# A change to a kernel

A Trainium2 kernel in Tile. Each change is traced through the code before it is run; then its result is given, and at the end why.

## The inputs

From the reference program:

~~~python
D_MODEL = 2048
BATCH = 1
SEQ = 256
DEPTH = 2
POOL_WINDOWS = (2, 4, 8, 16)
N_POOL_GROUPS = len(POOL_WINDOWS)
POOL_GROUP_DIM = D_MODEL // N_POOL_GROUPS
HEAD_DIM = 128
N_HEADS = D_MODEL // HEAD_DIM
DILATED_BRANCHES = ((128, 1), (512, 4), (2048, 16))
ATTN_BLOCK = 128
D_FF = 128 * ((8 * D_MODEL // 3 + 127) // 128)
CONV_WIDTH = 3
N_A_LAYERS = DEPTH // 2
N_B_LAYERS = DEPTH - N_A_LAYERS
DEEPNORM_ALPHA = (2.0 * DEPTH) ** 0.25
DEEPNORM_BETA = (8.0 * DEPTH) ** -0.25
LN_EPS = 1e-5
NEG_INF = -1e30
kernel_name = "yoco_pool_dilated_attn_convffn_deepnorm"
_drawn_inputs = setup_inputs
def setup_inputs(seed: int = 0) -> dict:
    key = jax.random.key(seed)
    ks = jax.random.split(key, 20)
    f32 = jnp.float32
    D, G, C, F = D_MODEL, N_POOL_GROUPS, POOL_GROUP_DIM, D_FF
    def nrm(k, shape, scale):
        return jax.random.normal(k, shape, f32) * scale
    return {
        "x": nrm(ks[0], (BATCH, SEQ, D), 1.0),
        "pool_w_in": nrm(ks[1], (N_A_LAYERS, D, D), D ** -0.5),
        "pool_w_grp": nrm(ks[2], (N_A_LAYERS, G, C, C), C ** -0.5),
        "pool_scale": 1.0 + nrm(ks[3], (N_A_LAYERS, D), 0.1),
        "pool_w_out": nrm(ks[4], (N_A_LAYERS, D, D), D ** -0.5 * DEEPNORM_BETA),
        "attn_w_q": nrm(ks[5], (N_B_LAYERS, D, D), D ** -0.5),
        "attn_w_o": nrm(ks[6], (N_B_LAYERS, D, D), D ** -0.5 * DEEPNORM_BETA),
        "shared_w_k": nrm(ks[7], (D, D), D ** -0.5),
        "shared_w_v": nrm(ks[8], (D, D), D ** -0.5 * DEEPNORM_BETA),
        "ffn_w_up": nrm(ks[9], (DEPTH, D, 2 * F), D ** -0.5 * DEEPNORM_BETA),
        "ffn_conv_w": nrm(ks[10], (DEPTH, CONV_WIDTH, 2 * F), CONV_WIDTH ** -0.5),
        "ffn_conv_b": nrm(ks[11], (DEPTH, 2 * F), 0.02),
        "ffn_w_down": nrm(ks[12], (DEPTH, F, D), F ** -0.5 * DEEPNORM_BETA),
        "ln1_g": 1.0 + nrm(ks[13], (DEPTH, D), 0.02),
        "ln1_b": nrm(ks[14], (DEPTH, D), 0.02),
        "ln2_g": 1.0 + nrm(ks[15], (DEPTH, D), 0.02),
        "ln2_b": nrm(ks[16], (DEPTH, D), 0.02),
    }
def setup_inputs(seed=0):
    import zlib
    import numpy as np
    out = dict(_drawn_inputs(seed))
    spreads = {}
    factors = {'ffn_conv_b': 8.0}
    for name, (base, spread) in spreads.items():
        noise = np.random.default_rng([zlib.crc32(name.encode()), seed]).standard_normal(out[name].shape)
        drawn = base * np.exp(spread * noise) if base else spread * noise
        out[name] = __import__('jax').numpy.asarray(drawn.astype(out[name].dtype))
    for name, factor in factors.items():
        out[name] = (out[name] * factor).astype(out[name].dtype)
    return out
~~~

## The kernel

This version passes the check below.

~~~python
import math
from contextlib import ExitStack
import concourse.bass as bass
import concourse.tile as tile
from concourse import mybir
from concourse._compat import with_exitstack
from concourse.masks import make_identity
F32 = mybir.dt.float32
F32R = mybir.dt.float32r
I32 = mybir.dt.int32
AF = mybir.ActivationFunctionType
OP = mybir.AluOpType
AX = mybir.AxisListType
D = 2048
T = 256
P = 128
NQ = 4
FF = 5504
NF = FF // P
ALPHA = 4.0 ** 0.25
EPS = 1e-5
SP_AHEAD = 3
LD_AHEAD = 5
NEG = -1e30
@with_exitstack
def trunk(ctx: ExitStack, tc: tile.TileContext, x, pool_w_in, pool_w_grp, pool_scale, pool_w_out,
          attn_w_q, attn_w_o, shared_w_k, shared_w_v, ffn_w_up, ffn_conv_w, ffn_conv_b, ffn_w_down,
          ln1_g, ln1_b, ln2_g, ln2_b, out):
    nc = tc.nc
    V, A, PE = nc.vector, nc.scalar, nc.tensor
    ctx.enter_context(tc.manual_schedule())
    const = ctx.enter_context(tc.tile_pool(name="const", bufs=1))
    rawp = ctx.enter_context(tc.tile_pool(name="rawp", bufs=2))
    wp = ctx.enter_context(tc.tile_pool(name="wp", bufs=SP_AHEAD + 1))
    xcp = ctx.enter_context(tc.tile_pool(name="xcp", bufs=7))
    hp = ctx.enter_context(tc.tile_pool(name="hp", bufs=5))
    lnp = ctx.enter_context(tc.tile_pool(name="lnp", bufs=1))
    psp = ctx.enter_context(tc.tile_pool(name="psp", bufs=8, space=bass.MemoryType.PSUM))
    def bank(nm):
        return psp.tile([P, 512], F32, name=nm, tag="ps")
    units = []
    state = {"loaded": 0, "split": 0, "done": 0}
    raw, wh, wl = {}, {}, {}
    pending = []
    def pieces(i, nk):
        return [slice(k, k + 1) for k in range(nk)] if i < 3 else [slice(0, nk)]
    def do_load(i):
        src = units[i][0]
        nk, n = src.shape[0] // P, src.shape[1]
        raw[i] = rawp.tile([P, nk, n], F32, name=f"raw{i}", tag="raw")
        rows = src.rearrange("(k p) n -> p k n", p=P)
        for s in pieces(i, nk):
            nc.sync.dma_start(raw[i][:, s], rows[:, s])
    def do_split(i):
        r = raw.pop(i)
        shape = [P, r.shape[1], r.shape[2]]
        wh[i] = wp.tile(shape, F32R, name=f"wh{i}", tag="wh")
        wl[i] = wp.tile(shape, F32R, name=f"wl{i}", tag="wl")
        for s in pieces(i, r.shape[1]):
            A.copy(wh[i][:, s], r[:, s])
            V.tensor_tensor(wl[i][:, s], r[:, s], wh[i][:, s].bitcast(F32), OP.subtract)
    def ahead(i):
        while state["loaded"] < min(len(units), i + LD_AHEAD + 1):
            do_load(state["loaded"])
            state["loaded"] += 1
        n = min(i, SP_AHEAD)
        while state["split"] < min(len(units), i + n + 1):
            do_split(state["split"])
            state["split"] += 1
    def later(n, fn):
        if n == 0:
            fn()
        else:
            pending.append([n, fn])
    def run_units(upto):
        while state["done"] < upto:
            i = state["done"]
            ahead(i)
            _, mm, post = units[i]
            mm(wh.pop(i), wl.pop(i))
            ready = [p for p in pending if p[0] <= 1]
            rest = [p for p in pending if p[0] > 1]
            for p in rest:
                p[0] -= 1
            pending[:] = rest
            for p in ready:
                p[1]()
            if post is not None:
                post()
            state["done"] += 1
    XW = T + 2
    def mm_quad(xq, ps, first, last, mode, mid):
        def go(h, l):
            nk, nb = h.shape[1], h.shape[2] // P
            order = [(k, m) for k in range(nk) for m in range(nb)]
            if last:
                order = [(k, m) for m in range(nb) for k in range(nk)]
            if first:
                for m in range(nb):
                    ps.append(bank("acc"))
            q = xq()
            n = XW if mode == "x" else T
            for i, (k, m) in enumerate(order):
                c = slice(m * P, (m + 1) * P)
                st, sp = first and k == 0, last and k == nk - 1
                if mode == "ab":
                    PE.matmul(ps[m], h[:, k, c], q[:, k, :, :T], start=st, stop=False)
                    PE.matmul(ps[m][:, :T], l[:, k, c], q[:, k, 0, :T], start=False, stop=sp)
                else:
                    PE.matmul(ps[m][:, :n], h[:, k, c], q[:, k, 0, :n], start=st, stop=False)
                    PE.matmul(ps[m][:, :n], h[:, k, c], q[:, k, 1, :n], start=False, stop=False)
                    PE.matmul(ps[m][:, :n], l[:, k, c], q[:, k, 0, :n], start=False, stop=sp)
                if mid is not None and i == 7:
                    mid()
        return go
    def group(w, r0s, c0, ncol, xqs, post, mode="ab", mids=()):
        ps = []
        for j, (r0, nr) in enumerate(r0s):
            last = j == len(r0s) - 1
            units.append((w[r0:r0 + nr, c0:c0 + ncol],
                          mm_quad(xqs[j], ps, j == 0, last, mode, mids[j] if j < len(mids) else None),
                          (lambda: post(ps)) if last else None))
    def group_tm(w, r0s, c0, ncol, xqs, post, apart=False):
        ps, held = [], []
        def go_t(h, l, q, t, j):
            nk = h.shape[1]
            s = slice(t * P, t * P + P)
            for k in range(nk):
                xh, xl = q[:, k, 0, s], q[:, k, 1, s]
                PE.matmul(ps[t], xh, h[:, k, :], start=j == 0 and k == 0, stop=False)
                PE.matmul(ps[t], xh, l[:, k, :], start=False, stop=False)
                PE.matmul(ps[t], xl, h[:, k, :], start=False, stop=j == len(r0s) - 1 and k == nk - 1)
        def mk(j):
            def go(h, l):
                if j == 0:
                    ps.extend([bank("t0"), bank("t1")])
                held.append((h, l, xqs[j]()))
                if not apart:
                    for t in range(2):
                        go_t(*held[j], t, j)
                    return
                go_t(*held[j], 0, j)
                if j == len(r0s) - 1:
                    post(0, ps[0])
                    for i in range(j + 1):
                        go_t(*held[i], 1, i)
            return go
        def done():
            for t in range(1 if apart else 0, 2):
                post(t, ps[t])
        for j, (r0, nr) in enumerate(r0s):
            units.append((w[r0:r0 + nr, c0:c0 + ncol], mk(j), done if j == len(r0s) - 1 else None))
    def quad_tile(nm):
        return xcp.tile([P, 4, 2, XW], F32R, name=nm, tag="xc")
    def lo_part(dst, src, n):
        V.tensor_tensor(dst[:, 0:n, 1, :T], src, dst[:, 0:n, 0, :T].bitcast(F32), OP.subtract)
    def split_act(dst, src):
        n = src.shape[1]
        A.copy(dst[:, 0:n, 0, :T], src)
        lo_part(dst, src, n)
    rows4 = [(512 * j, 512) for j in range(4)]
    pools = {}
    H, XC, XP, ST = {}, {}, {}, {}
    vec, cvec = [], []
    ident = const.tile([P, P], F32, name="ident")
    ones = const.tile([P, P], F32, name="ones")
    ones4 = const.tile([P, P], F32, name="ones4")
    epst = const.tile([P, 1], F32, name="epst")
    inv = const.tile([P, 1, 16], F32, name="inv")
    cnt = const.tile([P, 3, P], F32, name="cnt")
    negm = const.tile([P, 3, P], F32, name="negm")
    xsrcs = [lambda j=j: XC[j] for j in range(4)]
    psrcs = [lambda j=j: XP[j] for j in range(4)]
    def resid_add(c, first):
        def post(ps):
            for m in range(4):
                y = H[c][:, m, :]
                if first:
                    V.scalar_tensor_tensor(y, y, ALPHA, ps[m][:, :T], op0=OP.mult, op1=OP.add)
                else:
                    V.tensor_tensor(y, y, ps[m][:, :T], OP.add)
            for m in range(4):
                y = H[c][:, m, :]
                V.tensor_tensor(y, y, ps[m][:, T:], OP.add)
        return post
    def resid_last(c, first, lay, which, after):
        def post(ps):
            for m in range(4):
                y = H[c][:, m, :]
                if first and c == 0:
                    V.scalar_tensor_tensor(y, y, ALPHA, ps[m][:, :T], op0=OP.mult, op1=OP.add)
                else:
                    V.tensor_tensor(y, y, ps[m][:, :T], OP.add)
                if c == 3 and m % 2 == 1:
                    square(3, m - 1)
            if c == 0:
                later(1, lambda: shift(first, lay, which))
            elif c < 3:
                later(1, lambda: stats(c))
                later(2, lambda: xp(c, lay, which))
            else:
                folds(3)
                xp(3, lay, which)
                later(1, lambda: chain(ps[0], lay, which, after))
        return post
    def square(q, m):
        if m == 0:
            ST["sq"] = lnp.tile([P, 4, T], F32, name="sq", tag="sq")
        A.activation(ST["sq"][:, m:m + 2], H[q][:, m:m + 2], AF.Square)
    def fold(src, acc, nm):
        t2 = lnp.tile([P, 2, T], F32, name="fold2", tag="fold2")
        V.tensor_tensor(t2, src[:, 0:2, :], src[:, 2:4, :], OP.add)
        t1 = lnp.tile([P, T], F32, name=nm, tag="f1" if acc is not None else nm)
        V.tensor_tensor(t1, t2[:, 0, :], t2[:, 1, :], OP.add)
        if acc is None:
            return t1
        V.tensor_tensor(acc, acc, t1, OP.add)
        return acc
    def folds(q):
        ST["S"] = fold(H[q], ST["S"], "S")
        ST["Q"] = fold(ST["sq"], ST["Q"], "Q")
    def stats(q):
        square(q, 0)
        square(q, 2)
        folds(q)
    def shift(first, lay, which):
        s = fold(H[0], None, "S")
        ps = bank("shift")
        PE.matmul(ps[:, :T], ones4, s, start=True, stop=True)
        cs = lnp.tile([P, 1, T], F32, name="cs", tag="cs")
        A.copy(cs[:, 0, :], ps[:, :T])
        cb = cs.to_broadcast([P, 4, T])
        ST["S"] = ST["Q"] = None
        def pre(q):
            if first:
                V.scalar_tensor_tensor(H[q], H[q], ALPHA, cb, op0=OP.mult, op1=OP.subtract)
            else:
                V.tensor_tensor(H[q], H[q], cb, OP.subtract)
        def one():
            V.tensor_tensor(H[0], H[0], cb, OP.subtract)
            pre(1)
            stats(0)
        def two():
            xp(0, lay, which)
            pre(2)
            pre(3)
        later(1, one)
        later(2, two)
    def xp(q, lay, which):
        g0 = 32 * which
        XP[q] = t = quad_tile("xp")
        for m in range(4):
            g = vec[lay][:, g0 + 4 * q + m:g0 + 4 * q + m + 1]
            A.activation(t[:, m, 0, :T], H[q][:, m, :], AF.Copy, scale=g)
            V.scalar_tensor_tensor(t[:, m, 1, :T], H[q][:, m, :], g, t[:, m, 0, :T].bitcast(F32),
                                   op0=OP.mult, op1=OP.subtract)
        gb = vec[lay][:, g0:g0 + 32].rearrange("p (s k) -> p k s", s=2)[:, 4 * q:4 * q + 4]
        V.tensor_copy(t[:, :, 0, T:], gb)
        V.tensor_tensor(t[:, :, 1, T:], gb, t[:, :, 0, T:].bitcast(F32), OP.subtract)
    def chain(ps, lay, which, after):
        PE.matmul(ps[:, :T], ones, ST["S"], start=True, stop=True)
        PE.matmul(ps[:, T:], ones, ST["Q"], start=True, stop=True)
        msq = lnp.tile([P, T], F32, name="m2", tag="f1")
        A.activation(msq, ps[:, :T], AF.Square)
        mc = lnp.tile([P, 1, T], F32, name="mc", tag="S")
        A.copy(mc[:, 0, :], ps[:, :T])
        var = lnp.tile([P, T], F32, name="var", tag="Q")
        V.tensor_tensor(var, ps[:, T:], msq, OP.subtract)
        A.activation(var, var, AF.Sqrt, bias=epst)
        rs = lnp.tile([P, 1, T], F32, name="rs", tag="cs")
        mr = lnp.tile([P, T], F32, name="mr", tag="mr")
        ST["rs"], ST["mr"] = rs, mr
        mb, rb = mc.to_broadcast([P, 4, T]), rs.to_broadcast([P, 4, T])
        g0 = 32 * which
        def norm(q):
            V.tensor_tensor(H[q], H[q], mb, OP.subtract)
            V.tensor_tensor(H[q], H[q], rb, OP.mult)
        def affine(q):
            XC[q] = quad_tile("xc")
            for m in range(4):
                j = 4 * q + m
                A.activation(H[q][:, m, :], H[q][:, m, :], AF.Identity,
                             scale=vec[lay][:, g0 + j:g0 + j + 1], bias=vec[lay][:, g0 + 16 + j:g0 + 17 + j])
            A.copy(XC[q][:, :, 0, :T], H[q])
        def lo(q):
            lo_part(XC[q], H[q], 4)
            if after is not None:
                later(4, lambda: after(q))
        def one():
            V.reciprocal(rs[:, 0, :], var)
            V.tensor_tensor(mr, mc[:, 0, :], rs[:, 0, :], OP.mult)
            norm(0)
        later(1, one)
        for q in range(4):
            later(2 + q, lambda q=q: affine(q))
            if q < 3:
                later(2 + q, lambda q=q: norm(q + 1))
            later(3 + q, lambda q=q: lo(q))
    def norm_evac(ps, nb, tmp, dst):
        wgb = lnp.tile([P, 4, 2], F32, name="wgb", tag="wgb", bufs=2)
        for m in range(nb):
            A.copy(wgb[:, m, :], ps[m][:, T:XW])
        ts = []
        for m in range(nb):
            t = tmp()
            V.tensor_tensor(t, ps[m][:, :T], ST["rs"][:, 0, :], OP.mult)
            ts.append(t)
        for m in range(nb):
            V.scalar_tensor_tensor(ts[m], ST["mr"], wgb[:, m, 0:1], ts[m], op0=OP.mult, op1=OP.subtract)
            A.activation(dst(m), ts[m], AF.Identity, scale=-1.0, bias=wgb[:, m, 1:2])
    def turns(mark, n):
        a, b = units[mark:mark + n], units[mark + n:mark + 2 * n]
        units[mark:mark + 2 * n] = a[:n - 1] + b[:n - 1] + a[n - 1:] + b[n - 1:]
    def add_resid(w, rows, srcs, first):
        for c in range(4):
            group(w, rows, 512 * c, 512, srcs, resid_add(c, first))
    def add_last(w, rows, srcs, first, lay, which, after=None):
        for c in range(4):
            group(w, rows, 512 * c, 512, srcs, resid_last(c, first, lay, which, after), mode="a")
    PADW = 16
    pooled_q, mixed_q = {}, {}
    def pool_post(g):
        def post(ps):
            pp = pools["pool"]
            w = 2 << g
            p = pools["pb"][g % 2]
            for m in range(4):
                A.copy(p[:, m, PADW:], ps[m][:, :T])
            cur, lo, sh = p, 0, 1
            while sh < w:
                nxt = pp.tile([P, 4, PADW + T], F32, name="sw", tag="sw", bufs=2)
                V.tensor_tensor(nxt[:, :, lo + sh:], cur[:, :, lo + sh:], cur[:, :, lo:PADW + T - sh], OP.add)
                cur, lo, sh = nxt, lo + sh, 2 * sh
            po = pp.tile([P, 4, T], F32, name="po", tag="po")
            n = w - 1
            e = pp.tile([P, 4, 16], F32, name="edge", tag="edge", bufs=2)
            V.tensor_tensor(e[:, :, :n], cur[:, :, PADW:PADW + n], inv[:, :, :n].to_broadcast([P, 4, n]), OP.mult)
            V.tensor_tensor(po[:, :, :n], e[:, :, :n], p[:, :, PADW:PADW + n], OP.subtract)
            V.scalar_tensor_tensor(po[:, :, n:], cur[:, :, PADW + n:], 1.0 / w, p[:, :, PADW + n:],
                                   op0=OP.mult, op1=OP.subtract)
            pooled_q[g] = quad_tile("pooled")
            split_act(pooled_q[g], po)
        return post
    def grp_post(g):
        def post(ps):
            mixed_q[g] = t = quad_tile("mixed")
            for m in range(4):
                sc = vec[0][:, 64 + 4 * g + m:65 + 4 * g + m]
                A.activation(t[:, m, 0, :T], ps[m][:, :T], AF.Copy, scale=sc)
                V.scalar_tensor_tensor(t[:, m, 1, :T], ps[m][:, :T], sc, t[:, m, 0, :T].bitcast(F32),
                                       op0=OP.mult, op1=OP.subtract)
        return post
    XIN = {}
    def x_quad(q):
        xin = XIN
        H[q] = hp.tile([P, 4, T], F32, name="h", tag="h")
        XC[q] = quad_tile("xc")
        for half in range(2):
            ps = bank("xT")
            for kk in range(2):
                for t in range(2):
                    k = 2 * half + kk
                    PE.transpose(ps[:, kk * T + t * P:kk * T + t * P + P], xin[q, t][:, k * P:(k + 1) * P], ident)
            pv2 = ps.rearrange("p (k t) -> p k t", k=2)
            s = slice(2 * half, 2 * half + 2)
            A.copy(XC[q][:, s, 0, :T], pv2)
            V.tensor_tensor(XC[q][:, s, 1, :T], pv2, XC[q][:, s, 0, :T].bitcast(F32), OP.subtract)
            A.copy(H[q][:, s, :], pv2)
    def add_in(g, mids=()):
        group(pool_w_in[0], rows4, 512 * g, 512, xsrcs, pool_post(g), mode="a", mids=mids)
    def add_grp(g):
        group(pool_w_grp[0, g], [(0, 512)], 0, 512, [lambda: pooled_q[g]], grp_post(g), mode="a")
    marks = []
    add_in(3, mids=[lambda q=q: x_quad(q) for q in (1, 2, 3)])
    add_in(2)
    add_grp(3)
    add_in(1)
    add_grp(2)
    add_in(0)
    add_grp(1)
    mark = len(units)
    add_last(pool_w_out[0], [(512 * j, 512) for j in (3, 2, 1, 0)], [lambda j=j: mixed_q[j] for j in (3, 2, 1, 0)],
             True, 0, 0)
    outs = units[mark:]
    del units[mark:]
    units.extend(outs[:2])
    add_grp(0)
    units.extend(outs[2:])
    marks.append(len(units))
    def ffn(lay):
        w_up, w_dn = ffn_w_up[lay], ffn_w_down[lay]
        gq, gates = {}, {}
        def pads():
            u = pools["ffn"].tile([P, 4, 2 + T], F32, name="u", tag="t4")
            V.memset(u[:, :, 0:2], 0.0)
            return u
        def evac(ps, nb, xmode):
            fp = pools["ffn"]
            u = pads()
            def tmp():
                return fp.tile([P, T], F32, name="ut", tag="t1", bufs=4)
            if xmode:
                norm_evac(ps, nb, tmp, lambda m: u[:, m, 2:])
                return u
            for m in range(nb):
                t = tmp()
                A.copy(t, ps[m][:, T:])
                V.tensor_tensor(u[:, m, 2:], ps[m][:, :T], t, OP.add)
            return u
        def conv(u, blk0, nb):
            cv = cvec[lay]
            c = pools["ffn"].tile([P, 4, T], F32, name="c", tag="t4")
            for m in range(nb):
                j = blk0 + m
                A.activation(c[:, m, :], u[:, m, 2:], AF.Identity, scale=cv[:, 2, j:j + 1], bias=cv[:, 3, j:j + 1])
            for i in (1, 0):
                for m in range(nb):
                    j = blk0 + m
                    V.scalar_tensor_tensor(c[:, m, :], u[:, m, i:i + T], cv[:, i, j:j + 1], c[:, m, :],
                                           op0=OP.mult, op1=OP.add)
            return c
        def gate_post(q, nb, xmode):
            def post(ps):
                u = evac(ps, nb, xmode)
                def two():
                    c = conv(u, 4 * q, nb)
                    def three():
                        s = u[:, :nb, 2:]
                        A.activation(s, c[:, :nb], AF.Sigmoid)
                        V.tensor_tensor(c[:, :nb], s, c[:, :nb], OP.mult)
                        gates[q] = c
                    later(1, three)
                later(1, two)
            return post
        def val_post(q, nb, xmode):
            def post(ps):
                u = evac(ps, nb, xmode)
                c = conv(u, NF + 4 * q, nb)
                def two():
                    s = gates.pop(q)
                    V.tensor_tensor(s[:, :nb], s[:, :nb], c[:, :nb], OP.mult)
                    gq[q] = quad_tile("g")
                    split_act(gq[q], s[:, :nb])
                later(1, two)
            return post
        def up(q):
            nb = min(4, NF - 4 * q)
            x0 = q == 0
            group(w_up, rows4, 512 * q, nb * P, psrcs if x0 else xsrcs, gate_post(q, nb, x0),
                  mode="x" if x0 else "ab")
            group(w_up, rows4, FF + 512 * q, nb * P, psrcs if x0 else xsrcs, val_post(q, nb, x0),
                  mode="x" if x0 else "ab")
        def down(qs, last=False):
            rows = [(512 * q, min(512, FF - 512 * q)) for q in qs]
            srcs = [lambda q=q: gq[q] for q in qs]
            mark = len(units)
            if lay == 1:
                for c in range(4):
                    group_tm(w_dn, rows, 512 * c, 512, srcs, tm_post(c, last), apart=last and c == 3)
            elif last:
                add_last(w_dn, rows, srcs, False, 0, 1)
            else:
                add_resid(w_dn, rows, srcs, qs[0] == 0)
            turns(mark, len(rows))
        for a, b in ((0, 3), (3, 6), (6, 8), (8, 11)):
            for q in range(a, b):
                up(q)
            down(range(a, b), b == 11)
    HT = {}
    def to_tokens(q):
        v = hp.tile([P, 4, T], F32, name="ht", tag="h").rearrange("p a t -> p (a t)").rearrange("p (t c) -> p t c", t=2)
        for t in range(2):
            ps = bank("hT")
            for m in range(4):
                PE.transpose(ps[:, m * P:(m + 1) * P], H[q][:, m, t * P:(t + 1) * P], ident)
            A.activation(v[:, t, :], ps, AF.Copy, scale=ALPHA)
        HT[q] = v
    def tm_post(c, last):
        def post(t, ps):
            y = HT[c][:, t, :]
            V.tensor_tensor(y, y, ps, OP.add)
            if not last:
                return
            if c == 0 and t == 0:
                ST["bn"] = lnp.tile([P, 2, 4, 6], F32, name="bn", tag="bn")
            V.bn_stats(ST["bn"][:, t, c, :], y)
            if c == 2 and t == 1:
                for nm, w in (("g", ln2_g), ("b", ln2_b)):
                    r = rawp.tile([P, 4, 512], F32, name=nm, tag="raw")
                    nc.sync.dma_start(r.rearrange("p a c -> p (a c)"), w[1:2, :].to_broadcast([P, D]))
                    ST[nm] = r
            if c == 3:
                mv = lnp.tile([P, 4], F32, name="mv", tag="mv", bufs=2)
                V.bn_aggr(mv[:, 0:2], ST["bn"][:, t])
                A.activation(mv[:, 2:3], mv[:, 1:2], AF.Sqrt, bias=epst)
                V.reciprocal(mv[:, 3:4], mv[:, 2:3])
                for cc in range(4):
                    z = HT[cc][:, t, :]
                    V.scalar_tensor_tensor(z, z, mv[:, 0:1], ST["g"][:, cc, :], op0=OP.subtract, op1=OP.mult)
                    V.scalar_tensor_tensor(z, z, mv[:, 3:4], ST["b"][:, cc, :], op0=OP.mult, op1=OP.add)
                    nc.sync.dma_start(out[0, t * P:(t + 1) * P, 512 * cc:512 * cc + 512], z)
        return post
    ffn(0)
    marks.append(len(units))
    scale = 1.0 / math.sqrt(P)
    qk, pr, oq, pT, vts = {}, {}, {}, {}, {}
    def v_post(c):
        def post(t, ps):
            if t == 0:
                vts[c] = pools["attn"].tile([P, 2, 512], F32, name="vt", tag="vt", bufs=2)
                A.copy(vts[c][:, 0, :], ps)
            else:
                V.tensor_copy(vts[c][:, 1, :], ps)
                later(1, lambda: transposes(c))
                later(2, lambda: outputs(c))
        return post
    def qk_post(nm, hq):
        def post(ps):
            ap = pools["attn"]
            o = ap.tile([P, 4, T], F32, name=nm, tag=nm)
            qk[nm] = o
            def tmp():
                return ap.tile([P, T], F32, name="qt", tag="t1", bufs=4)
            if hq == 0:
                norm_evac(ps, 4, tmp, lambda m: o[:, m, :])
            else:
                for m in range(4):
                    t = tmp()
                    A.copy(t, ps[m][:, T:])
                    V.tensor_tensor(o[:, m, :], ps[m][:, :T], t, OP.add)
            if nm == "q":
                later(1, lambda: scores(hq, range(0, 2)))
                later(2, lambda: scores(hq, range(2, 4)))
        return post
    def scores(hq, ms):
        ap = pools["attn"]
        for m in ms:
            ps = bank("s")
            q, k = qk["q"][:, m, :], qk["k"][:, m, :]
            PE.matmul(ps[:, 0:P], q[:, :P], k[:, :P], start=True, stop=True)
            PE.matmul(ps[:, P:3 * P], q[:, P:], k, start=True, stop=True)
            s = ap.tile([P, 3, P], F32, name="p", tag="p", bufs=4)
            sf, nf, cf = (t.rearrange("p a b -> p (a b)") for t in (s, negm, cnt))
            V.scalar_tensor_tensor(sf, ps[:, :3 * P], scale, nf, op0=OP.mult, op1=OP.add)
            mx = ap.tile([P, 6], F32, name="mx", tag="mx", bufs=4)
            parts = ((0, slice(0, P)), (1, slice(P, 3 * P)))
            for t, sl in parts:
                V.tensor_reduce(mx[:, t:t + 1], sf[:, sl], AX.X, OP.max)
            V.tensor_scalar(mx[:, 2:4], mx[:, 0:2], -1.0, None, op0=OP.mult)
            for t, sl in parts:
                A.activation(sf[:, sl], sf[:, sl], AF.Exp, bias=mx[:, 2 + t:3 + t])
            pr[hq, m] = (s, mx)
        for m in ms:
            s, mx = pr[hq, m]
            sf, cf = (t.rearrange("p a b -> p (a b)") for t in (s, cnt))
            for t, sl in parts:
                V.scalar_tensor_tensor(sf[:, sl], sf[:, sl], 1.0, cf[:, sl], op0=OP.mult, op1=OP.mult,
                                       accum_out=mx[:, 4 + t:5 + t])
            V.reciprocal(mx[:, 0:2], mx[:, 4:6])
            for t, sl in parts:
                V.tensor_scalar(sf[:, sl], sf[:, sl], mx[:, t:t + 1], None, op0=OP.mult)
    def transposes(hq):
        for m in range(4):
            ps = bank("pT")
            s, _ = pr.pop((hq, m))
            for i in range(3):
                PE.transpose(ps[:, i * P:(i + 1) * P], s[:, i, :], ident)
            t = pools["attn"].tile([P, 3 * P], F32, name="pTs", tag="pT", bufs=4)
            A.copy(t, ps[:, :3 * P])
            pT[hq, m] = t
    def outputs(hq):
        oq[hq] = quad_tile("o")
        vt = vts.pop(hq)
        for m in range(4):
            hd = slice(m * P, (m + 1) * P)
            ps = bank("o")
            t = pT.pop((hq, m))
            PE.matmul(ps[:, :T], vt[:, 0, hd], t[:, :T], start=True, stop=False)
            PE.matmul(ps[:, P:T], vt[:, 1, hd], t[:, T:], start=False, stop=True)
            A.copy(oq[hq][:, m, 0, :T], ps[:, :T])
            V.tensor_tensor(oq[hq][:, m, 1, :T], ps[:, :T], oq[hq][:, m, 0, :T].bitcast(F32), OP.subtract)
    for hq in range(4):
        x0 = hq == 0
        group(shared_w_k, rows4, 512 * hq, 512, psrcs if x0 else xsrcs, qk_post("k", hq), mode="x" if x0 else "ab")
        group(attn_w_q[0], rows4, 512 * hq, 512, psrcs if x0 else xsrcs, qk_post("q", hq), mode="x" if x0 else "ab")
        group_tm(shared_w_v, rows4, 512 * hq, 512, xsrcs, v_post(hq))
    add_last(attn_w_o[0], rows4, [lambda j=j: oq[j] for j in range(4)], True, 1, 0, after=to_tokens)
    marks.append(len(units))
    ffn(1)
    marks.append(len(units))
    with tc.tile_pool(name="start", bufs=1) as stp:
        for q in range(NQ):
            for t in range(2):
                XIN[q, t] = stp.tile([P, 512], F32, name=f"xin{q}{t}")
                nc.sync.dma_start(XIN[q, t], x[0, t * P:(t + 1) * P, 512 * q:512 * q + 512])
            if q < 2:
                do_load(q)
                state["loaded"] = q + 1
        make_identity(nc, ident)
        V.memset(ones, 1.0 / D)
        V.memset(ones4, 4.0 / D)
        V.memset(epst, EPS)
        for c in range(16):
            nc.gpsimd.memset(inv[:, :, c:c + 1], 1.0 / (c + 1))
        vrow, crow = [], []
        for l in range(2):
            n = 80 if l == 0 else 64
            r = stp.tile([80, P], F32, name=f"vrow{l}")
            for j, w in enumerate((ln1_g, ln1_b, ln2_g, ln2_b)):
                nc.gpsimd.dma_start(r[16 * j:16 * j + 16], w[l].rearrange("(k p) -> k p", p=P))
            if l == 0:
                nc.gpsimd.dma_start(r[64:80], pool_scale[0].rearrange("(k p) -> k p", p=P))
            vrow.append((r, n))
            cr = stp.tile([2 * NF, 4, P], F32, name=f"crow{l}")
            nc.gpsimd.dma_start(cr[:, 0:3, :], ffn_conv_w[l].rearrange("j (k p) -> k j p", p=P))
            nc.gpsimd.dma_start(cr[:, 3, :], ffn_conv_b[l].rearrange("(k p) -> k p", p=P))
            crow.append(cr)
        x_quad(0)
        def late_consts():
            for l in range(2):
                r, n = vrow[l]
                ps = bank("vT")
                PE.transpose(ps[:, :n], r[:n], ident[:n, :n])
                t = const.tile([P, 80], F32, name=f"vec{l}")
                A.copy(t[:, :n], ps[:, :n])
                vec.append(t)
                ps = bank("cT")
                for j in range(4):
                    PE.transpose(ps[:, 128 * j:128 * j + 2 * NF], crow[l][:, j, :], ident[:2 * NF, :2 * NF])
                t = const.tile([P, 4, 2 * NF], F32, name=f"cv{l}")
                A.copy(t, ps.rearrange("p (j c) -> p j c", j=4)[:, :, :2 * NF])
                cvec.append(t)
        run_units(3)
        late_consts()
    with tc.tile_pool(name="pool", bufs=1) as pp:
        pools["pool"] = pp
        pools["pb"] = [pp.tile([P, 4, PADW + T], F32, name=f"pb{i}") for i in range(2)]
        for b in pools["pb"]:
            V.memset(b[:, :, :PADW], 0.0)
        def masks():
            dist = pp.tile([P, 3, P], F32, name="dist")
            for i in range(3):
                nc.gpsimd.iota(dist[:, i, :], pattern=[[-1, P]], base=P * (i == 1), channel_multiplier=1,
                               allow_small_or_imprecise_dtypes=True)
            idist = pp.tile([P, 3, P], I32, name="idist")
            im = pp.tile([P, 3, P], I32, name="im")
            fm = pp.tile([P, 3, P], F32, name="fm")
            V.tensor_copy(idist, dist)
            V.tensor_scalar(cnt, dist, float(P), None, op0=OP.is_le)
            for dil in (4, 16):
                V.tensor_scalar(im, idist, dil - 1, None, op0=OP.bitwise_and)
                V.tensor_copy(fm, im)
                V.scalar_tensor_tensor(cnt, fm, 0.0, cnt, op0=OP.is_equal, op1=OP.add)
            V.scalar_tensor_tensor(cnt, dist, 0.0, cnt, op0=OP.is_ge, op1=OP.mult)
            V.tensor_scalar(negm, cnt, 0.0, NEG, op0=OP.is_equal, op1=OP.mult)
        later(7, masks)
        run_units(marks[0])
    with tc.tile_pool(name="ffn0", bufs=4) as fp:
        pools["ffn"] = fp
        run_units(marks[1])
    with tc.tile_pool(name="attn", bufs=1) as ap:
        pools["attn"] = ap
        run_units(marks[2])
    with tc.tile_pool(name="ffn1", bufs=4) as fp:
        pools["ffn"] = fp
        run_units(marks[3])
_INS = ["x", "pool_w_in", "pool_w_grp", "pool_scale", "pool_w_out", "attn_w_q", "attn_w_o", "shared_w_k",
        "shared_w_v", "ffn_w_up", "ffn_conv_w", "ffn_conv_b", "ffn_w_down", "ln1_g", "ln1_b", "ln2_g", "ln2_b"]
_OUTS = [((1, 256, 2048), "float32")]
def kernel(**inputs):
    import numpy as _np
    import concourse.bacc as _bacc
    import concourse.tile as _tile
    from concourse import mybir as _mybir
    from concourse.bass_utils import run_bass_kernel_spmd as _run
    nc = _bacc.Bacc("TRN2", target_bir_lowering=False, num_devices=1)
    arrays, args = {}, []
    for name in _INS:
        a = _np.ascontiguousarray(inputs[name])
        arrays[f"in_{name}_dram"] = a
        args.append(nc.dram_tensor(f"in_{name}_dram", a.shape, _mybir.dt.from_np(a.dtype), kind="ExternalInput").ap())
    for i, (shape, dtype) in enumerate(_OUTS):
        dt = _mybir.dt.from_np(_np.dtype(dtype))
        args.append(nc.dram_tensor(f"out_{i}_dram", shape, dt, kind="ExternalOutput").ap())
    with _tile.TileContext(nc) as tc:
        trunk(tc, *args)
    r = _run(nc, [arrays], core_ids=[0])
    got = tuple(r.results[0][f"out_{i}_dram"] for i in range(len(_OUTS)))
    return got[0]
~~~

## The check

Each version is built for the chip and then run in the instruction-level simulator with its race detector on. The run must end, and the outputs must be finite and agree with the reference within bounds. A version can fail by a data race, a semaphore race, a deadlock, NaN or inf, wrong values, a read of memory that it has not written, or a refusal by the build. The simulator fills memory that was never written with NaN and refuses most reads of bytes that still belong to an earlier tile. Tile gives a tile its slot at its first write; tiles of one tag take their slots in the order in which the code first writes them, while other ready work may be reordered; a deadlock over slots is found when the kernel is built.

## Change 1, to the kernel above

~~~diff
--- before.py
+++ after.py
@@ -30,7 +30,7 @@
     V, A, PE = nc.vector, nc.scalar, nc.tensor
     ctx.enter_context(tc.manual_schedule())
     const = ctx.enter_context(tc.tile_pool(name="const", bufs=1))
-    rawp = ctx.enter_context(tc.tile_pool(name="rawp", bufs=2))
+    rawp = ctx.enter_context(tc.tile_pool(name="rawp", bufs=3))
     wp = ctx.enter_context(tc.tile_pool(name="wp", bufs=SP_AHEAD + 1))
     xcp = ctx.enter_context(tc.tile_pool(name="xcp", bufs=7))
     hp = ctx.enter_context(tc.tile_pool(name="hp", bufs=5))
@@ -63,7 +63,7 @@
         while state["loaded"] < min(len(units), i + LD_AHEAD + 1):
             do_load(state["loaded"])
             state["loaded"] += 1
-        n = min(i, SP_AHEAD)
+        n = 0 if i < 3 else SP_AHEAD
         while state["split"] < min(len(units), i + n + 1):
             do_split(state["split"])
             state["split"] += 1
@@ -194,14 +194,16 @@
                 if c == 3 and m % 2 == 1:
                     square(3, m - 1)
             if c == 0:
-                later(1, lambda: shift(first, lay, which))
+                s = fold(H[0], None, "S")
+                later(2, lambda: shift(s, first, lay, which))
             elif c < 3:
-                later(1, lambda: stats(c))
-                later(2, lambda: xp(c, lay, which))
+                n = 3 if c == 1 and not first else 1
+                later(n, lambda: stats(c))
+                later(n + 1, lambda: xp(c, lay, which))
             else:
                 folds(3)
                 xp(3, lay, which)
-                later(1, lambda: chain(ps[0], lay, which, after))
+                later(2, lambda: chain(ps[0], lay, which, after))
         return post
     def square(q, m):
         if m == 0:
@@ -223,8 +225,7 @@
         square(q, 0)
         square(q, 2)
         folds(q)
-    def shift(first, lay, which):
-        s = fold(H[0], None, "S")
+    def shift(s, first, lay, which):
         ps = bank("shift")
         PE.matmul(ps[:, :T], ones4, s, start=True, stop=True)
         cs = lnp.tile([P, 1, T], F32, name="cs", tag="cs")
@@ -331,7 +332,7 @@
                 nxt = pp.tile([P, 4, PADW + T], F32, name="sw", tag="sw", bufs=2)
                 V.tensor_tensor(nxt[:, :, lo + sh:], cur[:, :, lo + sh:], cur[:, :, lo:PADW + T - sh], OP.add)
                 cur, lo, sh = nxt, lo + sh, 2 * sh
-            po = pp.tile([P, 4, T], F32, name="po", tag="po")
+            po = pp.tile([P, 4, PADW + T], F32, name="po", tag="sw", bufs=2)[:, :, :T]
             n = w - 1
             e = pp.tile([P, 4, 16], F32, name="edge", tag="edge", bufs=2)
             V.tensor_tensor(e[:, :, :n], cur[:, :, PADW:PADW + n], inv[:, :, :n].to_broadcast([P, 4, n]), OP.mult)
@@ -365,7 +366,7 @@
             s = slice(2 * half, 2 * half + 2)
             A.copy(XC[q][:, s, 0, :T], pv2)
             V.tensor_tensor(XC[q][:, s, 1, :T], pv2, XC[q][:, s, 0, :T].bitcast(F32), OP.subtract)
-            A.copy(H[q][:, s, :], pv2)
+            later(1 if q == 0 else 2, lambda s=s, pv2=pv2: A.copy(H[q][:, s, :], pv2))
     def add_in(g, mids=()):
         group(pool_w_in[0], rows4, 512 * g, 512, xsrcs, pool_post(g), mode="a", mids=mids)
     def add_grp(g):
@@ -385,7 +386,7 @@
     del units[mark:]
     units.extend(outs[:2])
     add_grp(0)
-    units.extend(outs[2:])
+    units.extend([outs[2], outs[4], outs[3]] + outs[5:])
     marks.append(len(units))
     def ffn(lay):
         w_up, w_dn = ffn_w_up[lay], ffn_w_down[lay]
@@ -507,12 +508,14 @@
     def v_post(c):
         def post(t, ps):
             if t == 0:
-                vts[c] = pools["attn"].tile([P, 2, 512], F32, name="vt", tag="vt", bufs=2)
+                vts[c] = pools["attn"].tile([P, 2, 512], F32, name="vt", tag="vt")
                 A.copy(vts[c][:, 0, :], ps)
             else:
                 V.tensor_copy(vts[c][:, 1, :], ps)
-                later(1, lambda: transposes(c))
-                later(2, lambda: outputs(c))
+                later(1, lambda: transposes(c, (0, 1)))
+                later(2, lambda: outputs(c, (0, 1)))
+                later(2, lambda: transposes(c, (2, 3)))
+                later(3, lambda: outputs(c, (2, 3)))
         return post
     def qk_post(nm, hq):
         def post(ps):
@@ -520,7 +523,7 @@
             o = ap.tile([P, 4, T], F32, name=nm, tag=nm)
             qk[nm] = o
             def tmp():
-                return ap.tile([P, T], F32, name="qt", tag="t1", bufs=4)
+                return ap.tile([P, T], F32, name="qt", tag="t1", bufs=2)
             if hq == 0:
                 norm_evac(ps, 4, tmp, lambda m: o[:, m, :])
             else:
@@ -529,8 +532,8 @@
                     A.copy(t, ps[m][:, T:])
                     V.tensor_tensor(o[:, m, :], ps[m][:, :T], t, OP.add)
             if nm == "q":
-                later(1, lambda: scores(hq, range(0, 2)))
-                later(2, lambda: scores(hq, range(2, 4)))
+                later(2, lambda: scores(hq, range(0, 2)))
+                later(3, lambda: scores(hq, range(2, 4)))
         return post
     def scores(hq, ms):
         ap = pools["attn"]
@@ -559,19 +562,20 @@
             V.reciprocal(mx[:, 0:2], mx[:, 4:6])
             for t, sl in parts:
                 V.tensor_scalar(sf[:, sl], sf[:, sl], mx[:, t:t + 1], None, op0=OP.mult)
-    def transposes(hq):
-        for m in range(4):
+    def transposes(hq, ms):
+        for m in ms:
             ps = bank("pT")
             s, _ = pr.pop((hq, m))
             for i in range(3):
                 PE.transpose(ps[:, i * P:(i + 1) * P], s[:, i, :], ident)
-            t = pools["attn"].tile([P, 3 * P], F32, name="pTs", tag="pT", bufs=4)
+            t = pools["attn"].tile([P, 3 * P], F32, name="pTs", tag="pT", bufs=2)
             A.copy(t, ps[:, :3 * P])
             pT[hq, m] = t
-    def outputs(hq):
-        oq[hq] = quad_tile("o")
-        vt = vts.pop(hq)
-        for m in range(4):
+    def outputs(hq, ms):
+        if ms[0] == 0:
+            oq[hq] = quad_tile("o")
+        vt = vts[hq]
+        for m in ms:
             hd = slice(m * P, (m + 1) * P)
             ps = bank("o")
             t = pT.pop((hq, m))
@@ -602,20 +606,26 @@
         V.memset(epst, EPS)
         for c in range(16):
             nc.gpsimd.memset(inv[:, :, c:c + 1], 1.0 / (c + 1))
+        x_quad(0)
+        run_units(3)
+    with tc.tile_pool(name="pool", bufs=1) as pp:
+        pools["pool"] = pp
+        pools["pb"] = [pp.tile([P, 4, PADW + T], F32, name=f"pb{i}") for i in range(2)]
+        for b in pools["pb"]:
+            V.memset(b[:, :, :PADW], 0.0)
         vrow, crow = [], []
         for l in range(2):
             n = 80 if l == 0 else 64
-            r = stp.tile([80, P], F32, name=f"vrow{l}")
+            r = pp.tile([80, P], F32, name=f"vrow{l}")
             for j, w in enumerate((ln1_g, ln1_b, ln2_g, ln2_b)):
                 nc.gpsimd.dma_start(r[16 * j:16 * j + 16], w[l].rearrange("(k p) -> k p", p=P))
             if l == 0:
                 nc.gpsimd.dma_start(r[64:80], pool_scale[0].rearrange("(k p) -> k p", p=P))
             vrow.append((r, n))
-            cr = stp.tile([2 * NF, 4, P], F32, name=f"crow{l}")
+            cr = pp.tile([2 * NF, 4, P], F32, name=f"crow{l}")
             nc.gpsimd.dma_start(cr[:, 0:3, :], ffn_conv_w[l].rearrange("j (k p) -> k j p", p=P))
             nc.gpsimd.dma_start(cr[:, 3, :], ffn_conv_b[l].rearrange("(k p) -> k p", p=P))
             crow.append(cr)
-        x_quad(0)
         def late_consts():
             for l in range(2):
                 r, n = vrow[l]
@@ -630,33 +640,28 @@
                 t = const.tile([P, 4, 2 * NF], F32, name=f"cv{l}")
                 A.copy(t, ps.rearrange("p (j c) -> p j c", j=4)[:, :, :2 * NF])
                 cvec.append(t)
-        run_units(3)
-        late_consts()
-    with tc.tile_pool(name="pool", bufs=1) as pp:
-        pools["pool"] = pp
-        pools["pb"] = [pp.tile([P, 4, PADW + T], F32, name=f"pb{i}") for i in range(2)]
-        for b in pools["pb"]:
-            V.memset(b[:, :, :PADW], 0.0)
-        def masks():
-            dist = pp.tile([P, 3, P], F32, name="dist")
-            for i in range(3):
-                nc.gpsimd.iota(dist[:, i, :], pattern=[[-1, P]], base=P * (i == 1), channel_multiplier=1,
-                               allow_small_or_imprecise_dtypes=True)
-            idist = pp.tile([P, 3, P], I32, name="idist")
-            im = pp.tile([P, 3, P], I32, name="im")
-            fm = pp.tile([P, 3, P], F32, name="fm")
+        later(2, late_consts)
+        run_units(marks[0])
+    with tc.tile_pool(name="ffn0", bufs=4) as fp:
+        pools["ffn"] = fp
+        def masks(i):
+            dist = fp.tile([P, P], F32, name="dist", tag="dist", bufs=1)
+            nc.gpsimd.iota(dist, pattern=[[-1, P]], base=P * (i == 1), channel_multiplier=1,
+                           allow_small_or_imprecise_dtypes=True)
+            idist = fp.tile([P, P], I32, name="idist", tag="idist", bufs=1)
+            im = fp.tile([P, P], I32, name="im", tag="im", bufs=1)
+            fm = fp.tile([P, P], F32, name="fm", tag="fm", bufs=1)
+            cn = cnt[:, i, :]
             V.tensor_copy(idist, dist)
-            V.tensor_scalar(cnt, dist, float(P), None, op0=OP.is_le)
+            V.tensor_scalar(cn, dist, float(P), None, op0=OP.is_le)
             for dil in (4, 16):
                 V.tensor_scalar(im, idist, dil - 1, None, op0=OP.bitwise_and)
                 V.tensor_copy(fm, im)
-                V.scalar_tensor_tensor(cnt, fm, 0.0, cnt, op0=OP.is_equal, op1=OP.add)
-            V.scalar_tensor_tensor(cnt, dist, 0.0, cnt, op0=OP.is_ge, op1=OP.mult)
-            V.tensor_scalar(negm, cnt, 0.0, NEG, op0=OP.is_equal, op1=OP.mult)
-        later(7, masks)
-        run_units(marks[0])
-    with tc.tile_pool(name="ffn0", bufs=4) as fp:
-        pools["ffn"] = fp
+                V.scalar_tensor_tensor(cn, fm, 0.0, cn, op0=OP.is_equal, op1=OP.add)
+            V.scalar_tensor_tensor(cn, dist, 0.0, cn, op0=OP.is_ge, op1=OP.mult)
+            V.tensor_scalar(negm[:, i, :], cn, 0.0, NEG, op0=OP.is_equal, op1=OP.mult)
+        for i in range(3):
+            later(30 + 2 * i, lambda i=i: masks(i))
         run_units(marks[1])
     with tc.tile_pool(name="attn", bufs=1) as ap:
         pools["attn"] = ap
~~~

### Trace

1. The diff in order.
   - `rawp` goes from 2 to 3 slots.
   - `ahead` splits nothing ahead for units 0 to 2.
   - `resid_last`: the fold of `H[0]` moves into the post, `shift` to delay 2, `stats(1)`/`xp(1)` to 3/4 when not first, and `chain` to delay 2.
   - `po` joins tag `sw`.
   - `x_quad` delays the copies into `H`, so its PSUM banks are held longer.
   - `outs[4]` is issued before `outs[3]`.
   - In attention, `vt` has 1 slot, `t1` 2 and `pT` 2. `transposes`/`outputs` work in halves, and scores run one unit later.
   - `vrow`/`crow` and `late_consts` move to pool `pool`. `masks` moves to `ffn0` in three parts.

2. Space in bytes per partition.
   - Outer pools: const 8096, raw 3*8192 = 24576, wp 65536, xcp 7*8256 = 57792, hp 20480, lnp about 11584. Together they are 188064.
   - `start` adds 16384.
   - `pool` adds pb 8704, sw 8704, edge 512, vrow 1024 and crow 4096, which is 23040, total 211104.
   - `ffn0` adds 16512 + 4096 + 2048 = 22656, total 210720.
   - `attn` adds 8192 + 2048 + 6144 + 128 + 3072 + 4096 = 23680, total 211744.
   - The Trainium skill (SBUF) leaves about 208 KiB, 212992. By the same sum the earlier version reached 179872 + 32896 = 212768 and built. Every phase fits.

3. Start-up splits. Units 0, 1 and 2 each split themselves just before `mm`. At i = 3, splits 3 to 6 need four pairs of slots, and units 0 to 2 have already issued their matmuls. The slots free up.

4. Do the delayed `H` copies exhaust the 8 banks?
   - `x_quad(0)` takes 2, unit 0 takes 4, and `x_quad(1)` at i == 7 takes 2, making 8.
   - The q = 0 copies fire after unit 0's matmuls.
   - `x_quad(2)` in unit 1 takes those two. The q = 1 copies fire after unit 1, and `x_quad(3)` takes that pair in unit 2.
   - The q = 3 copies fire after unit 3, and unit 4 then finds four free banks.
   - The lambda binds `s` and `pv2`, and `q` is the function's own parameter. `H` is first read at the output projection, much later.

5. `late_consts` fires after unit 4. `vec[0]` is first read by `grp_post(3)` at unit 8, so it exists. The rows reach `crow` and `vrow` by DMAs issued in the same pool, before the transposes.

6. `po` in `sw` with g = 3 has four `nxt` tiles alternating between two slots. The last `cur` sits in one, and `po` takes the slot of its predecessor, whose last reader was the final doubling add. Then `po` reads `cur` and `p` only. For g = 0 there is one `nxt` and a second slot for `po`. This closes.

7. Output reorder: `outs[0]`, `outs[1]`, grp0, `outs[2]`, `outs[4]`, `outs[3]`, `outs[5]` and on.
   - `outs[4]` takes the four banks that `grp_post(0)` has read. `outs[3]` ends group 0 at time t.
   - `shift` runs at t+2 and `one` at t+3. Group c = 1 also ends at t+3, with pending work run before its post.
   - Thus `pre(1)` scales `H[1]` by ALPHA before the sum is added, as it must. `pre(2)` and `pre(3)` run at t+4, while c = 2 ends at t+7.
   - `stats(0)` at t+3 precedes `stats(1)` at t+4.

8. End of `ffn0`, three rows, with turns. Posts fall at u4 (c0), u5 (c1), u8 (c2), u11 (c3).
   - `shift` u6, `one` u7, `stats(1)` u8, `xp(1)` u9, `stats(2)` u9.
   - With the old delay `stats(1)` would have preceded `pre(1)` at u7. The 3 closes that.
   - The early `s` in tag `S` is read by `shift` before `stats(0)` writes the next `S` tile.

9. Chain at L+2: `one` is at L+3, before `gate_post` at L+4 reads `ST["rs"]`. `affine(3)` is at L+7 and needs an eighth quad. `XP[0]` has its last read in unit L+5, so a slot frees. `lo(3)` at L+8 precedes unit L+12, the first reader of `XC[3]`. Held `ps[0]` plus four new banks stays within eight.

10. Attention halves.
    - Pending order is T01 at V+1, then O01, T23 at V+2, then O23 at V+3. O01 reads both `pT` slots before T23 refills them.
    - `oq[3]` is complete at V+3 and read at V+4.
    - `vt` is rewritten 12 units after its previous write, past O23. Scores at Q+2 and Q+3 precede T01 at Q+5, and the next `k` tile comes at Q+8.

11. `t1` with 2 slots.
    - For hq > 0 each `t` is written, added and finished before the next pair, so two are enough.
    - For hq = 0, `norm_evac` first runs `t = tmp()` and the multiply for m = 0..3, and only then reads `ts[0]` in `V.scalar_tensor_tensor(ts[m], ST["mr"], ...)`. The third multiply needs a slot released only by the later `V` and `A` operations on `ts[0]` or `ts[1]`. Is this a slot cycle?
    - In strict code order on the vector queue it would be one.
    - The stated scheduling rule fixes only the order of first writes within a tag, and lets other ready work be reordered. The operation on `ts[0]` is no first write of `t1`. It needs `ts[0]`, `wgb` and `mr`, all made earlier, and its activation writes `o`, whose slot is free. It can be placed ahead of the blocked multiply, release slot 0, then the same for slot 1.
    - The effect of `manual_schedule` on this is not printed, so a residual doubt about a deadlock stays.

12. `masks(i)` fires at 30, 32 and 34 units into `ffn0`, each part filling `cnt[:, i]` and `negm[:, i]` with the same bases as before. All are written before attention reads them. The one-slot temporaries are consumed in sequence, and the iota writes SBUF.

13. Orders, banks and bytes close. The riskiest new access is the third `qt` tile in `norm_evac`. The freedom to place the `ts[0]` work ahead of it closes that access, and strict vector order would turn it into a build-time deadlock. The forecast is a pass, with deadlock as the main alternative.

Verdict before the run: it passes the check (chance of passing: 62 in 100).

### Result

The version deadlocked.

~~~text
DeadlockException: Deadlock detected!
Tile qt_9126 (needed by I-9127, InstTensorTensor from kernel.py::307) is waiting for a slot of tag 't1' of pool 'attn' (bufs=2); all of that tag's slots are held by qt_9122, qt_9124.
Tile raw178_9205 (needed by I-9206, InstDMACopy from kernel.py::53) is waiting for a slot of tag 'raw' of pool 'rawp' (bufs=3); all of that tag's slots are held by raw175_8996, raw176_9054, raw177_9138.
If the tiles on a line above must be live at the same time, raise bufs= for their tag or give some of them another tag.
  line 690, in kernel: with _tile.TileContext(nc) as tc:
~~~

## Trying a fix

Step 11 found it: `qt_9126` is the third `t1` tile of `norm_evac` for hq = 0, with both slots held by `qt_9122` and `qt_9124`. The line on `raw178_9205` likely only follows from the stall. A repair must finish each tile within two slots.

~~~diff
--- before.py
+++ after.py
@@ -302,12 +302,9 @@
         for m in range(nb):
             A.copy(wgb[:, m, :], ps[m][:, T:XW])
-        ts = []
         for m in range(nb):
             t = tmp()
             V.tensor_tensor(t, ps[m][:, :T], ST["rs"][:, 0, :], OP.mult)
-            ts.append(t)
-        for m in range(nb):
-            V.scalar_tensor_tensor(ts[m], ST["mr"], wgb[:, m, 0:1], ts[m], op0=OP.mult, op1=OP.subtract)
-            A.activation(dst(m), ts[m], AF.Identity, scale=-1.0, bias=wgb[:, m, 1:2])
+            V.scalar_tensor_tensor(t, ST["mr"], wgb[:, m, 0:1], t, op0=OP.mult, op1=OP.subtract)
+            A.activation(dst(m), t, AF.Identity, scale=-1.0, bias=wgb[:, m, 1:2])
     def turns(mark, n):
         a, b = units[mark:mark + n], units[mark + n:mark + 2 * n]
~~~

Each temporary is multiplied, corrected and read by its activation before a third is asked for, so two slots suffice and the arithmetic is unchanged. No bytes are added; restoring four slots would take the trace's 211744 to 213792, above 212992. The feed-forward callers keep four slots. The remaining risk is a fault that the deadlock hid, further on in the attention halves or `ffn1` or in an earlier phase, since nothing has been simulated yet; the recounted orders close, so a pass is likely. Chance of passing: 88 in 100.

The patched version passed the check.

The pass confirms that two `t1` slots suffice when each tile is finished before the next; the patched version was not run on a chip. It cures the fault and keeps `bufs=2`. It gives up the four multiplies issued ahead of the corrections, also in the feed-forward callers, whose four slots did not require that. Restoring four slots was weighed by arithmetic, not run. The "must" of the try is too strict: four slots would also remove this cycle, if the roughly 1,000 bytes by which the sum then exceeds about 212,800 were freed elsewhere.

## Why change 1 failed

In `norm_evac` the third multiply waits for a slot that only the work on `ts[0]` or `ts[1]` can free, and that work begins with vector operations written after the blocked multiply. The build did not place that operation ahead of it; that `tc.manual_schedule()` fixes the order is likely, not stated by the message. Before change 1, `bufs=4` for `qt` matched exactly the four tiles that `norm_evac` holds.

On a chip. The build stops while the instructions are being ordered, so no program exists and nothing reaches a chip.

The trace in hindsight. Step 11 went wrong. It found the site and the cycle ("In strict code order on the vector queue it would be one"), then dismissed it with "It can be placed ahead of the blocked multiply". That assumed that the freedom to reorder other ready work applied here, although the kernel opens with `ctx.enter_context(tc.manual_schedule())`. Step 11 mentioned that line only as residual doubt.

The printed code pointed the other way. The kernel spaces its work by hand with `later(n, ...)`, which suggests that it relies on the written order.

Step 13 repeated the assumption and turned a located cycle into a pass forecast. The claim in step 11 for `hq > 0` holds: there each `qt` is written and consumed before the next one. The patched version gives `norm_evac` the same form. Step 6 is wrong in a detail: `po` also reads `e`. That tile has a tag of its own, `edge`, so the conclusion of the step stands.

To carry over. When a change lowers `bufs=` for a tag, count the tiles of that tag which every helper, including one called through a `tmp` callback, first writes before the code reaches the first one's last reader. If the count exceeds `bufs=`, see whether that reader, or an operation that it waits for, comes after the blocked write on the same engine. In a kernel under `manual_schedule`, do not rely on the scheduler moving it ahead. A blocked write on another queue can simply wait, as long as that reader waits neither for it nor for anything behind it on its queue: `ahead(0)` issues loads up to unit 5 on `nc.sync` before `do_split(0)`, with three `raw` slots, and the patched version passes.
